# A change to a kernel

A Trainium2 kernel in raw Bass. Each change is traced through the code before it is run; then its result is given, and at the end why.

## The inputs

From the reference program:

~~~python
D_MODEL = 1024
BATCH = 1
SEQ = 256
DEPTH = 2
GRID_W = 64
CTX_LEN = 256
HEAD_DIM = 64
MIX_WIDTH = D_MODEL
A_HEADS = 6
A_KV = 2
A_WINDOW = 128
A_BLOCK = 128
B_HEADS = 4
B_KV = 2
B_BLOCK = 128
C_HEADS = 6
NA_KH = 8
NA_KW = 16
D_FF = 2816
ROPE_THETA = 10000.0
EPS = 1e-6
N_MOD = 9
NEG = -1e30
KV_WIDTHS = (A_KV, A_KV, B_KV, B_KV, C_HEADS, C_HEADS)
W_IN_COLS = MIX_WIDTH + sum(KV_WIDTHS) * HEAD_DIM
DEPTH_2 = 1
RWKV_HEADS = 8
RWKV_HEAD_DIM = 64
RWKV_DIM = RWKV_HEADS * RWKV_HEAD_DIM
RWKV_W_LORA = 64
RWKV_A_LORA = 64
RWKV_G_LORA = 128
RWKV_GN_EPS = 64e-5
MLA_HEADS = 8
MLA_Q_LORA = 256
MLA_KV_LORA = 128
MLA_NOPE_DIM = 64
MLA_ROPE_DIM = 32
MLA_V_DIM = 64
MLA_DIM = MLA_HEADS * MLA_V_DIM
ROPE_BASE = 10000.0
DIFF_HEADS = 4
DIFF_QK_DIM = 64
DIFF_V_DIM = 2 * DIFF_QK_DIM
DIFF_DIM = DIFF_HEADS * DIFF_V_DIM
REL_BUCKETS = 32
REL_MAX_DISTANCE = 128
CONV_WIDTH = 3
N_BRANCHES = 3
Q_BLOCK = 128
NORM_EPS = 1e-6
MLA_COLS = MLA_Q_LORA + MLA_KV_LORA + MLA_ROPE_DIM
def setup_inputs(seed=0):
    out = dict(first_inputs(seed))
    for name, value in second_inputs(seed + 1).items():
        if name != "x":
            out[name + "_2"] = value
    return out
def setup_inputs(seed=0):
    import zlib
    import numpy as np
    out = dict(_drawn_inputs(seed))
    spreads = {}
    factors = {'norm_ffn1': 8.0,
     'norm_mix': 8.0,
     'q_norm_glob': 8.0,
     'k_norm_glob': 8.0,
     'sink_win': 8.0,
     'rpb_nbr': 8.0,
     'norm_ffn2': 8.0,
     'b_gate_2': 2.699,
     'rwkv_w2_2': 38.654,
     'rwkv_a0_2': 5.447,
     'rwkv_k_k_2': 22.506,
     'rwkv_k_a_2': 3.374,
     'rwkv_ln_w_2': 16.006,
     'rwkv_ln_b_2': 36.051,
     'mla_q_norm_2': 8.0,
     'mla_kv_norm_2': 7.249,
     'diff_subln_2': 12.447,
     'ffn_conv_b_2': 13.861,
     'norm_ffn_2': 5.307}
    for name, (base, spread) in spreads.items():
        noise = np.random.default_rng([zlib.crc32(name.encode()), seed]).standard_normal(out[name].shape)
        drawn = base * np.exp(spread * noise) if base else spread * noise
        out[name] = jnp.asarray(drawn.astype(out[name].dtype))
    for name, factor in factors.items():
        out[name] = (out[name] * factor).astype(out[name].dtype)
    return out
~~~

## The kernel

This version passes the check below. Parts that the changes do not touch are left out, as marked.

~~~python
import numpy as np
import concourse.bass as bass
from concourse import mybir
from concourse.alu_op_type import AluOpType as ALU
F32 = mybir.dt.float32
F32R = mybir.dt.float32r
I32 = mybir.dt.int32
ACT = mybir.ActivationFunctionType
AX = mybir.AxisListType
P = 128
D = 1024
KC = D // P
S = 256
# ... lines 14 to 30 left out
MH = 8
MN, MR = 64, 32
# ... lines 33 to 38 left out
MLA_SCALE = (MN + MR) ** -0.5
# ... lines 40 to 111 left out
def const_columns():
# ... lines 113 to 124 left out
    c.add("rope_sign", 1)
# ... lines 126 to 137 left out
def constants():
# ... lines 139 to 175 left out
    put("rope_sign", np.where(p % 32 < 16, -1.0, 1.0)[:, None])
# ... lines 177 to 215 left out
def panel_array(name, inp):
# ... lines 217 to 253 left out
    if kind == "mla_in":
        cq = pairs(tiles(w2[:, rw:rw + 256]))
        kr = [rw + 384 + i for i in range(32)]
        swapped = kr[16:] + kr[:16]
        return np.concatenate([cq, pairs(tiles(w2, [rw + 256 + i for i in range(128)]
# ... lines 259 to 274 left out
def lay_out(inp):
# ... lines 276 to 314 left out
    uq = np.asarray(inp["mla_w_uq_2"][0]).reshape(2, P, MH, MN + MR).transpose(1, 0, 2, 3)
    half = MR // 2
    uq = np.concatenate([uq, uq[..., MN + half:], uq[..., MN:MN + half]], 3)
    ukv = np.asarray(inp["mla_w_ukv_2"][0]).reshape(P, MH, 2, MN).transpose(0, 2, 1, 3)
    small = np.concatenate([
        uq.reshape(P, -1), ukv.reshape(P, -1),
# ... lines 321 to 333 left out
SM_UQ, SM_UKV = 0, 2 * MH * P
SM_WA = SM_UKV + 2 * MH * MN
# ... lines 336 to 340 left out
    def after(self, *marks):
        for m in marks:
            if m is None:
                continue
            if isinstance(m, list):
                self.after(*m)
                continue
            sem, value = m
            if self.seen.get(sem.name, 0) < value:
                self.q.wait_ge(sem, value)
                self.seen[sem.name] = value
    def do(self, instruction):
        self.n += 1
        instruction.then_inc(self.sem, 1)
        return (self.sem, self.n)
# ... lines 356 to 370 left out
class Stream:
# ... lines 372 to 381 left out
        self.slot, self.there, self.before = {}, {}, {}
# ... lines 383 to 400 left out
        before = self.before[kind][n.base]
# ... lines 402 to 416 left out
        before = None
# ... lines 418 to 444 left out
    def split(self, ph, j):
# ... lines 446 to 451 left out
        a.activation(self.hi[to][:, 0:n], raw[:, 0:n], ACT.Copy).then_inc(self.s_hi, 1)
# ... lines 453 to 455 left out
    def split_piece(self, ph, k, piece):
# ... lines 457 to 460 left out
        if piece == 0:
# ... lines 462 to 464 left out
            self.first_half = a.do(a.q.activation(self.hi[to][:, cols], self.raw[slot][:, cols], ACT.Copy))
        elif piece == 2:
            a.q.activation(self.hi[to][:, cols], self.raw[slot][:, cols], ACT.Copy).then_inc(self.s_hi, 1)
# ... lines 468 to 479 left out
    def split_hi(self, ph, k, i):
# ... lines 481 to 486 left out
        r = a.q.activation(self.hi[to][:, cols], self.raw[slot][:, cols], ACT.Copy)
# ... lines 488 to 505 left out
        after = PHASES[k + 1] if k + 1 < len(PHASES) else None
# ... lines 507 to 577 left out
def build(nc, ins, out):
    class e:
        pass
    e.T = Engine(nc, nc.tensor, "pe_done")
# ... lines 582 to 618 left out
    def cst(name, width=P, k=0):
        o = CC.at[name] + k
        if o >= CC.kept:
            return tables[0][:, o - tables[1]:o - tables[1] + width]
        return const[:, o:o + width]
# ... lines 624 to 668 left out
        for hh in range(6):
# ... lines 670 to 872 left out
    def norm(streams, coeff, then, twice=False, rd=None):
# ... lines 874 to 919 left out
        def wide_hi(g, par, marks):
# ... lines 921 to 926 left out
            return [act.do(act.q.activation(wide(to_hi, g), by_two(sil[par][:, :]), ACT.Copy))]
# ... lines 928 to 932 left out
        before = None
# ... lines 934 to 985 left out
    def finish_hidden(n, dst, sq0):
        def finish(m, par, G):
            k = Count(sq0 + m.base, m.step, m.reg)
            act.q.wait_ge(st.s_ev, G.plus(1))
            act.q.activation(dst[0][:, at(m), 0:n], prod[par][:, 0:n], ACT.Copy).then_inc(s_hh, 1)
# ... lines 991 to 1040 left out
    def residual(m, bank, n, gate, off=0):
# ... lines 1042 to 1092 left out
        for hh in range(DH):
# ... lines 1094 to 1113 left out
    for l in range(L1):
# ... lines 1115 to 1235 left out
        def tile_out(kind, c, n, j, bank, done):
            def evacuate():
                act.after(done)
                if kind == "v":
                    r = act.do(act.q.activation(v_feat[:, :], bank[:, :], ACT.Copy))
                elif (kind, c) in squares:
                    gain, t = ("q_gain", qT) if kind == "q" else ("k_gain", kT)
                    act.do(act.q.activation(squares[kind, c][:, 0:n], bank[:, 0:n], ACT.Square))
                    r = act.do(act.q.activation(t[:, c, 0:n], bank[:, 0:n], ACT.Copy, scale=vcol((gain, l))))
                elif kind == "q":
                    r = act.do(act.q.activation(qT[:, c, 0:n], bank[:, 0:n], ACT.Copy, scale=HD ** -0.5))
                else:
                    r = act.do(act.q.activation(kT[:, c, :], bank[:, :], ACT.Copy))
# ... lines 1249 to 1252 left out
        def v_turn(c):
# ... lines 1254 to 1260 left out
            def evacuate():
                act.after(done)
                prepared["v", c] = bank_free[j] = act.do(act.q.activation(
                    vt[:, :, c * P:(c + 1) * P], bank[:, :].rearrange("p (t c) -> p t c", t=4), ACT.Copy))
# ... lines 1265 to 1471 left out
        copied = [None]
        def transposes(i, s):
# ... lines 1474 to 1476 left out
            pe.after(m["norm"], copied[0])
# ... lines 1478 to 1489 left out
            copied[0] = act.do(act.q.activation(dst, src, ACT.Copy))
            m["copied"] = copied[0]
        def values(i):
# ... lines 1493 to 1498 left out
            pe.after(prepared["v", kc], marks[i]["copied"], quads_done.get(quad - 1))
# ... lines 1500 to 1505 left out
        def split_y(i):
# ... lines 1507 to 1511 left out
            hi = act.do(act.q.activation(y_hi[:, c, col], banks[5][:, 0:S], ACT.Copy))
# ... lines 1513 to 1563 left out
    for engine in (pe, act, dve):
# ... lines 1565 to 1613 left out
    trig = place("trig", [P, 2, S], trig_at)
# ... lines 1615 to 1628 left out
    cq, ckv = gates_at(12, 2), gates_at(14, 1)[:, 0, :]
    rp = slice(64, 96)
    krr = gates_at(15, 2)
# ... lines 1632 to 1647 left out
            for kc in range(2 * q, 2 * q + 2):
                pe.after(ready[kc])
                for b in range(2):
                    r = three(side_target(0, b), tile_of(slot, b * KC + kc), chunk_of(u_one, kc, 0, S), kc == 0, kc == KC - 1)
        for kc in range(4 * (q % 2), 4 * (q % 2) + 4) if n else ():
            if name == "diff_in" and k >= 4:
                w = (whi[slot][:, kc * 256:(kc + 1) * 256], wlo[slot][:, kc * 256:(kc + 1) * 256])
                r = three(side_target(n, b), chunk_of(u_one, kc, b * P, b * P + P), w, kc == 0, kc == KC - 1)
            else:
                r = three(side_target(n, b), tile_of(slot, b * KC + kc), chunk_of(u_one, kc, 0, S), kc == 0, kc == KC - 1)
        if q == 3:
            r.then_inc(st.s_pe, 1)
    def side_evac(n):
        name, k = side_list[n]
        act.q.wait_ge(st.s_pe, PHASE[name].first + k + 1)
        if name == "rwkv_in":
            for b in range(2):
                c = RWKV_ORDER[2 * k + b]
                buf = shift[(2 * k + b) % 4]
                act.after(mixed.get(RWKV_ORDER[2 * k + b - 4]) if k >= 2 else None)
                copied = act.do(act.q.activation(buf[:, 1:S + 1], side_target(n, b), ACT.Copy))
                r = act.q.activation(mix[:, c, :], side_target(n, b), ACT.Copy, scale=rest_mu[:, c:c + 1])
                if b == 0:
                    scaled = act.do(r)
                    dve.after(copied, scaled)
                else:
                    r.then_inc(s_side, 1)
                    dve.after(copied, (s_side, n + 1))
                mixed[c] = dve.do(dve.q.scalar_tensor_tensor(out=mix[:, c, :], in0=buf[:, 0:S], scalar=vcol("mu", c),
                                                             in1=mix[:, c, :], op0=ALU.mult, op1=ALU.add))
            return
        if name == "diff_in":
            if k >= 4:
                r = act.q.activation(gates_at(2 * k, 2),
                                     banks[6 + n % 2][:, :].rearrange("p (t c) -> p t c", t=2), ACT.Copy)
            else:
                dst, c = (qd, 2 * k) if k < 2 else (kd, 2 * k - 4)
                for b in range(2):
                    r = act.q.activation(dst[:, c + b, :], side_target(n, b), ACT.Copy,
                                         scale=HD ** -0.5 if k < 2 else 1.0)
        elif name == "mla_in" and k == 0:
            for b in range(2):
                r = act.q.activation(cq[:, b, :], side_target(n, b), ACT.Copy)
        elif name == "mla_in":
            act.q.activation(ckv[:, :], side_target(n, 0), ACT.Copy)
            for x in range(2):
                r = act.q.activation(krr[rp, x, :], side_target(n, 1)[64 + 32 * x:96 + 32 * x, :], ACT.Copy)
        else:
            for b in range(2):
                c = 2 * GATE_ORDER[k] + b
                act.after(gates_free[c])
                r = act.q.activation(gates_at(c, 1)[:, 0, :], side_target(n, b), ACT.Identity, bias=vcol("b_gate_2", c))
        r.then_inc(s_side, 1)
    def side_panels():
        for n in range(len(side_list)):
            for q in range(4):
                side_quarter(n, q)
                if q == 0 and n >= 1:
                    side_flush(n)
                name, k = side_list[n + 1] if n + 1 < len(side_list) else ("branch", 0)
                if n < 16:
                    if q == 0 and n > 0:
                        st.split(PHASE[name], Count(k))
                else:
                    for piece in ((0,), (1, 2), (3,), ())[q]:
                        st.split_piece(PHASE[name], k, piece)
                yield
        side_flush(len(side_list))
    def side_flush(n):
        if side_at[0] < n:
            side_evac(n - 1)
            side_at[0] = n
    side = side_panels()
    def dense(quarters):
        for _ in range(quarters):
            next(side, None)
            side_quarters[0] += 1
    def side_done(name, k):
        n = side_list.index((name, k))
        assert side_at[0] > n, (name, k)
# ... lines 1728 to 1733 stand in the diff
        z = dve.do(dve.q.tensor_copy(ang, prow[rp, :]))
        dve.after(z)
        z = dve.do(dve.q.tensor_scalar(ang, ang, cst("inv_freq", 1)[rp], None, ALU.mult))
        dve.after(z)
        z = dve.do(dve.q.tensor_scalar(turns, ang, float(np.float32(1 / (2 * np.pi))), ROUND, ALU.mult, ALU.add))
        dve.after(z)
        z = dve.do(dve.q.tensor_scalar(turns, turns, ROUND, None, ALU.subtract))
        yield
        for part_of_turn in TWO_PI:
            dve.after(z)
            z = dve.do(dve.q.scalar_tensor_tensor(out=ang, in0=turns, scalar=-part_of_turn, in1=ang, op0=ALU.mult, op1=ALU.add))
        dve.after(z)
        pi = float(np.nextafter(np.float32(np.pi), np.float32(0)))
        z = dve.do(dve.q.tensor_scalar(ang, ang, pi, -pi, ALU.min, ALU.max))
        dve.after(z)
        z = dve.do(dve.q.scalar_tensor_tensor(out=cos_t, in0=ang, scalar=-1.0, in1=ang, op0=ALU.mult, op1=ALU.min))
        dve.after(z)
        yield dve.do(dve.q.tensor_scalar(cos_t, cos_t, float(np.pi / 2), None, ALU.add))
    for i in range(4):
        dense(2)
        x2 = scaled_rows("norm_final", [], range(2 * i, 2 * i + 2))
    dense(1)
    act.after(mixed[12], mixed[13])
    m1 = act.do(act.q.activation(mix[:, 13, :], mix[:, 13, :], ACT.Sigmoid))
    m0 = act.do(act.q.activation(mix[0:64, 12, :], mix[0:64, 12, :], ACT.Tanh))
    dense(2)
    pe.after(m0, mixed[12], wag_ready, (s_side, 1), x2[-1])
    for c in range(4):
        z = pe.q.matmul(banks[c][:, 0:S], wag[0:64, c * P:(c + 1) * P], mix[0:64, 12, :], start=True, stop=True)
    zdone = pe.do(z)
    for c in range(4):
        z = pe.q.matmul(banks[4 + c // 2][:, (c % 2) * S:(c % 2 + 1) * S], wag[64:128, c * P:(c + 1) * P], mix[64:128, 12, :], start=True, stop=True)
    adone = pe.do(z)
    act.after(zdone)
    for c in range(4):
        sg = act.do(act.q.activation(dec[:, c, :], banks[c][:, 0:S], ACT.Sigmoid, bias=vcol("w0", c)))
    dve.after(sg)
    z0 = dve.do(dve.q.memset(W1[:, 0, :], 1.0))
    z1 = dve.do(dve.q.memset(Pb[:, :, :, 0:1], 1.0))
    dve.after(z0)
    for c in range(4):
        for k in range(NCH):
            scanned = dve.do(dve.q.tensor_tensor_scan(Pb[:, c, k, 1:CH + 1], W1[:, 0, :], dec[:, c, k * CH:(k + 1) * CH],
                                                      0.0, ALU.mult, ALU.add))
    act.after(adone)
    for c in range(4):
        ag = act.do(act.q.activation(aa[:, c, :], banks[4 + c // 2][:, (c % 2) * S:(c % 2 + 1) * S],
                                       ACT.Sigmoid, bias=vcol("a0", c)))
    dense(2)
    pe.after(sg, m1)
    for c in range(4):
        z = pe.q.matmul(banks[c][:, 0:S], wag[:, 512 + c * P:512 + (c + 1) * P], mix[:, 13, :], start=True, stop=True)
    gdone = pe.do(z)
    act.after(gdone)
    for c in range(4):
        gg_done = act.do(act.q.activation(gg[:, c, :], banks[c][:, 0:S], ACT.Copy))
    dve.after(*[mixed[c] for c in range(4, 8)])
    for c in range(4):
        kk0 = dve.do(dve.q.tensor_scalar(kk[:, c, :], K_[:, c, :], vcol("k_k", c), None, ALU.mult))
    dve.after(ag)
    for c in range(4):
        t = dve.do(dve.q.tensor_scalar(bonus[:, c, :], aa[:, c, :], -1.0, vcol("k_a", c), ALU.add, ALU.mult))
    dve.after(t)
    kp = dve.do(dve.q.scalar_tensor_tensor(out=flat4(K_), in0=flat4(bonus[:, :, :]), scalar=1.0, in1=flat4(K_),
                                           op0=ALU.add, op1=ALU.mult))
    act.after(scanned, z1)
    passed = Pb[:, :, :, 1:CH + 1].rearrange("p c k t -> p (c k) t")
    grown = act.do(act.q.activation(dec[:, :, :].rearrange("p c (k t) -> p (c k) t", k=NCH), passed, ACT.Exp,
                                    scale=float(np.exp(-0.5))))
    act.after(grown)
    faded = act.do(act.q.activation(passed, passed, ACT.Exp, scale=-float(np.exp(-0.5))))
    lv = vcol("lambda", 0, 4 * HD).rearrange("p (a b d) -> p a b d", a=2, b=2)
    t = dve.do(dve.q.tensor_tensor(lamt[:, :].rearrange("p (a d) -> p a d", a=2), lv[:, :, 0, :], lv[:, :, 1, :], ALU.mult))
    dve.after(t)
    lam_sums = dve.do(dve.q.tensor_reduce(out=lam[:, 0:2], in_=lamt[:, :].rearrange("p (a d) -> p a d", a=2), axis=AX.X,
                                          op=ALU.add))
    act.after(kk0)
    sqk = act.do(act.q.activation(flat4(vT[:, :, :]), flat4(kk[:, :, :]), ACT.Square))
    act.after(lam_sums)
    lam_exp = act.do(act.q.activation(lam[:, 0:2], lam[:, 0:2], ACT.Exp))
# ... lines 1814 to 1914 left out
                    z = pe.q.matmul(banks[at_bank[c]][halves[hp], k * 2 * CH:(k + 1) * 2 * CH], part(src, c + off, k, hp),
                                    AR[halves[hp], c, k, :, :].rearrange("p a t -> p (a t)"), start=True, stop=True)
            z = pe.do(z)
            dve.after(z, tab2_ready)
            dve.after(gdone, *[mixed[x] for x in range(14)])
            mn_done = dve.do(dve.q.tensor_tensor(CP[i][:, c, :, :, :].rearrange("p k a t -> p k (a t)"),
                                                 banks[at_bank[c]][:, :].rearrange("p (k n) -> p k n", k=NCH),
                                                 mask, ALU.mult))
            masked_products.append(mn_done)
    dve.after(lam_exp)
    t = dve.do(dve.q.tensor_tensor(lam[:, 2:3], lam[:, 1:2], lam[:, 0:1], ALU.subtract))
    dve.after(t)
    lam_ready = dve.do(dve.q.tensor_scalar(lam[:, 3:4], lam[:, 2:3], -LAMBDA_INIT, None, ALU.add))
    betaT, kapT = kk, R
    id64 = [cst("ident")[halves[hp], 64 * hp:64 * hp + 64] for hp in range(2)]
    dense(1)
    pe.after(mn_done, tab2_ready)
    for i, (src, dst) in enumerate(((aa[:, :, :], betaT[:, :, :]), (K_, kapT), (V_, vT[:, :, :]))):
        z = both(lambda c, k, hp: pe.q.matmul(bank16(2 * i, c, k, hp), src[halves[hp], c, k * CH:(k + 1) * CH], id64[hp],
                                              start=True, stop=True))
        act.after(z, mn_done)
        for j in range(2):
            trd = act.do(act.q.activation(flat4(dst)[:, 512 * j:512 * j + 512], banks[2 * i + j][:, :], ACT.Copy))
    Tm, Xm, Mm = aa, dec, V_
    dve.after(trd)
    ident_rows = cst("ident64", CH).rearrange("p (o n) -> p o n", o=1).to_broadcast([P, 16, CH])
    def v16(t):
        return t.rearrange("p c (k t) -> p (c k) t", k=NCH)
    MabT = CP[0][:, :, :, 0, :].rearrange("p c k t -> p (c k) t")
    def masked(n):
        lev = cst("level", CH, n * CH).rearrange("p (o n) -> p o n", o=1).to_broadcast([P, 16, CH])
        return dve.do(dve.q.tensor_tensor(v16(Mm), MabT, lev, ALU.mult))
    def products(first_bank, left, right):
        for c in range(4):
            for k in range(NCH):
                for hp in range(2):
                    z = pe.q.matmul(bank16(first_bank, c, k, hp), part(left, c, k, hp), right(c, k, hp), start=True, stop=True)
        return pe.do(z)
    mask_done = masked(0)
    dve.after(mask_done)
    e1 = dve.do(dve.q.tensor_tensor(v16(TT[:, :, :]), ident_rows, v16(Mm), ALU.subtract))
    dense(2)
    pe.after(mask_done, trd)
    mt = products(4, Mm, lambda c, k, hp: cst("ident64", CH)[halves[hp], :])
    dve.after(mt, e1)
    mask_done = masked(1)
    for j in range(2):
        rows8 = cst("ident64", CH).rearrange("p (o n) -> p o n", o=1).to_broadcast([P, 8, CH])
        level_added = dve.do(dve.q.tensor_tensor(v16(Tm[:, :, :])[:, 8 * j:8 * j + 8, :], rows8,
                                                 banks[4 + j][:, :].rearrange("p (x t) -> p x t", t=CH), ALU.subtract))
    dense(2)
    pe.after(e1)
    for n in range(1, 6):
        final = n == 5
        pe.after(mask_done, level_added)
        mt = products(0, Mm, lambda c, kk_, hp: part(Tm, c, kk_, hp))
        act.after(mt)
        act.do(act.q.activation(flat4(Xm[:, :, :])[:, 0:512], banks[0][:, :], ACT.Copy))
        mt_copied = act.do(act.q.activation(flat4(Xm[:, :, :])[:, 512:1024], banks[1][:, :], ACT.Copy))
        if not final:
            dve.after(mt)
            mask_done = masked(n + 1)
        dense(1)
        pe.after(mt_copied)
        if not final:
            products(2, TT, lambda c, kk_, hp: part(Xm, c, kk_, hp))
        tmt = products(4, Xm, lambda c, kk_, hp: part(TT, c, kk_, hp))
        dve.after(tmt)
        for t_, first_bank in ((Tm, 2), (TT, 4))[final:]:
            for j in range(2):
                cols = slice(512 * j, 512 * j + 512)
                level_added = dve.do(dve.q.tensor_tensor(flat4(t_[:, :, :])[:, cols], flat4(t_[:, :, :])[:, cols],
                                                         banks[first_bank + j][:, :], ALU.subtract))
        if n == 1:
            turn_angles = angles()
            next(turn_angles)
        elif n == 2:
            angles_ready = next(turn_angles)
        elif n == 3:
            act.after(angles_ready)
# ... lines 1995 to 2000 stand in the diff
    YT = K_
    smalls_at = common_at + 8192
    smalls = place("uq_ukv", [P, SM_WA], smalls_at)
    assert smalls_at + 4 * SM_WA <= smalls_at + 14336
    s_small = nc.alloc_semaphore("uq_ukv_loaded")
    pool.after(tmt, mt_copied, level_added)
    pool.q.dma_start(smalls[:, :], ins["small"][:, 0:SM_WA]).then_inc(s_small, 16)
    sm_ready = (s_small, 16)
    rest_of_map(map_ready, (2, 3))
    dve.after(level_added)
    state = dve.do(dve.q.memset(St[:, :, :], 0.0))
    pe.after(level_added, state)
    act.after(level_added)
    def heads(fn):
        for c in range(4):
            for hp in range(2):
                r = fn(c, hp)
        return pe.do(r)
    def col4(b, c, hp):
        return banks[b][halves[hp], c * CH:(c + 1) * CH]
    latent_spread = place("latent_spread", [P, 4, P], smalls_at + 12288)
    latent_squares = [sil[1][:, 0:S], sil[1][:, S:2 * S], sil[0][:, S:2 * S]]
    latent_done = {}
    def latent_norm():
        act.after(side_done("mla_in", 0), side_done("mla_in", 1))
        for i in range(2):
            act.do(act.q.activation(latent_squares[i], cq[:, i, :], ACT.Square))
        sq = act.do(act.q.activation(latent_squares[2], ckv[:, :], ACT.Square))
        yield
        pe.after(sq)
        for t in range(2):
            for i in range(2):
                pe.q.matmul(banks[4][:, t:t + 1], latent_squares[i][:, t * P:(t + 1) * P], cst("ones", 1), start=(i == 0), stop=(i == 1))
        for t in range(2):
            z = pe.q.matmul(banks[4][:, 2 + t:3 + t], latent_squares[2][:, t * P:(t + 1) * P], cst("ones", 1), start=True, stop=True)
        z = pe.do(z)
        act.after(z)
        act.do(act.q.activation(latent_roots[:, 0:2], banks[4][:, 0:2], ACT.Sqrt, bias=cst("eps", 1), scale=1.0 / (2 * P)))
        z = act.do(act.q.activation(latent_roots[:, 2:4], banks[4][:, 2:4], ACT.Sqrt, bias=cst("eps", 1), scale=1.0 / P))
        dve.after(z)
        z = dve.do(dve.q.reciprocal(latent_roots[:, 0:4], latent_roots[:, 0:4]))
        dve.after(z, side_done("mla_in", 1), trig_ready)
        for i in range(4):
            spread_done = dve.do(dve.q.tensor_scalar(latent_spread[:, i, :], cst("ident"), latent_roots[:, i:i + 1], None, ALU.mult))
        yield
        pe.after(spread_done)
        z = pe.do(pe.q.matmul(banks[5][:, :], cst("ones"), latent_spread[:, :, :].rearrange("p a b -> p (a b)"), start=True, stop=True))
        z1 = dve.do(dve.q.tensor_tensor(krr[rp, 0, :], krr[rp, 0, :], cos_t, ALU.mult))
        z2 = dve.do(dve.q.tensor_tensor(krr[rp, 1, :], krr[rp, 1, :], sin_t, ALU.mult))
        dve.after(z)
        for i in range(2):
            dve.do(dve.q.scalar_tensor_tensor(out=cq[:, i, :], in0=cq[:, i, :], scalar=query_gain[:, i:i + 1],
                                              in1=banks[5][:, 0:S], op0=ALU.mult, op1=ALU.mult))
        latent_done["latents"] = dve.do(dve.q.scalar_tensor_tensor(
            out=ckv[:, :], in0=ckv[:, :], scalar=vcol("mla_kv_norm"), in1=banks[5][:, S:2 * S], op0=ALU.mult, op1=ALU.mult))
        latent_done["turned"] = z2
        yield
    latent = latent_norm()
    ycopied = None
    for k in range(NCH):
        def w1(c, hp):
            pe.q.matmul(col4(0, c, hp), CP[1][halves[hp], c, k, 0, :], part(vT, c, k, hp), start=True, stop=False)
            return pe.q.matmul(col4(0, c, hp), AR[halves[hp], c, k, 0, :], St[halves[hp], c, :], start=False, stop=True)
        z = heads(w1)
        act.after(z)
        z = act.do(act.q.activation(W1[:, :, :].rearrange("p c t -> p (c t)"), banks[0][:, 0:256], ACT.Copy, scale=-1.0))
        dense(1)
        pe.after(z)
        z = heads(lambda c, hp: pe.q.matmul(col4(1, c, hp), part(TT, c, k, hp), W1[halves[hp], c, :], start=True, stop=True))
        act.after(z)
        ud = act.do(act.q.activation(U[:, :, :].rearrange("p c t -> p (c t)"), banks[1][:, 0:256], ACT.Copy))
        dense(1)
        pe.after(ud)
        def new_state(c, hp):
            pe.q.matmul(col4(3, c, hp), part(betaT, c, k, hp), U[halves[hp], c, :], start=True, stop=False)
            return pe.q.matmul(col4(3, c, hp), kapT[halves[hp], c, k * CH:(k + 1) * CH], part(vT, c, k, hp),
                               start=False, stop=True)
        ns = heads(new_state)
        pe.after(ycopied)
        def outputs(c, hp):
# ... lines 2081 to 2093 left out
        ycopied = act.do(act.q.activation(YT[:, :, k * CH:(k + 1) * CH],
                                          banks[2][:, 0:256].rearrange("p (c t) -> p c t", c=4), ACT.Copy))
# ... lines 2096 to 2104 left out
    def split_to(hi, lo, src, *marks):
        act.after(*marks)
        z = act.do(act.q.activation(hi, src, ACT.Copy))
# ... lines 2108 to 2157 left out
    Q = place("mla_q", [P, MH, S], q_at)
    K2 = place("mla_k", [P, MH, S], q_at + 8192)
    vm = place("mla_v", [P, 2, 512], CP_at - 4096)
    assert q_at + 16384 <= CP_at - 4096 and attn_at + 16384 + 3072 + 2048 <= trig_at
    def causal_attention(name, units, score, prepare, n_maps, pv, stat, free, probs, probs_t, twin, before):
# ... lines 2163 to 2207 left out
        def transposes(i):
            qt = units[i][-1]
            pe.after(mk[i]["norm"], turned_free.get("copied"))
            for t in range(qt + 1):
                r = pe.q.transpose(banks[0][:, t * P:(t + 1) * P], probs[i % N_PROBS][:, 0, t * P:(t + 1) * P], cst("ident"))
            mk[i]["transposed"] = pe.do(r)
            pair = i // 2
            act.after(mk[i]["transposed"], mk[2 * (pair - 2) + 1]["pv"] if pair >= 2 else None)
            mk[i]["copied"] = turned_free["copied"] = act.do(act.q.activation(
                probs_t[pair % 2][:, 0:qt + 1, qt * P:(qt + 1) * P],
                banks[0][:, 0:(qt + 1) * P].rearrange("p (t q) -> p t q", t=qt + 1), ACT.Copy))
        def values(i):
            if units[i][-1] == 0:
                return
            pair = i // 2
            bank = banks[1][:, 0:S]
            pe.after(mk[i]["copied"], mk[i - 1]["copied"], turned_free.get("read"))
            r = pv(units[i], probs_t[pair % 2], bank)
            mk[i]["pv"] = pe.do(r)
            if name == "diff":
                for t in range(2):
                    gates_free[8 + 2 * (pair // 2) + t] = mk[i]["pv"]
            free[pair] = turned_free["read"] = finish_head(name, units[i], bank, mk[i]["pv"])
        scores(0)
        for i in range(len(units) + 3):
            if n_maps == 1 and i + 1 < len(units):
                scores(i + 1)
            if i < len(units):
                exponentials(i)
            if 1 <= i <= len(units):
                normalise(i - 1)
            if 2 <= i < len(units) + 2:
                transposes(i - 2)
            if i >= 3:
                values(i - 3)
            yield
            if n_maps == 2 and i + 1 < len(units):
                scores(i + 1)
    turned_free = {"copied": rwkv_out["centred"], "read": rwkv_out["centred"]}
    def finish_head(name, uu, bank, mark):
        if name == "diff":
            act.after(mark)
            return act.do(act.q.activation(diff_out[:, uu[0], :], bank[:, 0:S], ACT.Copy))
        hh = uu[0]
        rows_ = halves[hh % 2]
        dve.after(mark, rwkv_out["done"])
        t = dve.do(dve.q.tensor_copy(o_hi[1][rows_, hh // 2, :], bank[rows_, 0:S]))
        dve.after(t)
        return dve.do(dve.q.tensor_tensor(o_lo[1][rows_, hh // 2, :], bank[rows_, 0:S],
                                          o_hi[1][rows_, hh // 2, :].bitcast(F32), ALU.subtract))
    def diff_score(uu, m, bank):
        hh, qt = uu
        return pe.q.matmul(bank[:, 0:(qt + 1) * P], qd[halves[m], hh, qt * P:(qt + 1) * P],
                           kd[halves[m], hh, 0:(qt + 1) * P], start=True, stop=True)
    def diff_prepare(uu, m, bank):
        hh, qt = uu
        w = (qt + 1) * P
        dve.after(rel_ready[hh])
        return dve.do(dve.q.tensor_tensor(bank[:, 0:w], bank[:, 0:w], rel[:, hh, qt * P:qt * P + w], ALU.add))
    def diff_pv(uu, pt, bank):
        hh, _ = uu
        pe.q.matmul(bank[:, 0:S], vd(0, hh), pt[:, 0, :], start=True, stop=False)
        return pe.q.matmul(bank[:, P:S], vd(1, hh), pt[:, 1, P:S], start=False, stop=True)
    uq = smalls[:, SM_UQ:SM_UKV].rearrange("p (k h c) -> p k h c", k=2, h=MH)
    ukv = smalls[:, SM_UKV:SM_WA].rearrange("p (x n) -> p x n", x=2)
    mla_ready = {}
    def mla_inputs():
        dve.after(rwkv_out["done"], latent_done["turned"])
        kr_done = dve.do(dve.q.tensor_tensor(
            K2[rp, :, :], krr[rp, 0:1, :].to_broadcast([32, MH, S]), krr[rp, 1:2, :].to_broadcast([32, MH, S]), ALU.add))
        pe.after(latent_done["latents"], sm_ready, rwkv_out["spread_read"])
        act.after(rwkv_out["done"])
        for t in range(2):
            z = pe.q.matmul(banks[2 + t][:, :], ckv[:, t * P:(t + 1) * P], ukv[:, 1, :], start=True, stop=True)
        z = pe.do(z)
        act.after(z)
        for t in range(2):
            mla_ready["v"] = act.do(act.q.activation(vm[:, t, :], banks[2 + t][:, :], ACT.Copy))
        yield
        qfree = [mla_ready["v"], mla_ready["v"]]
        dve.after(kr_done)
        for hh in range(MH):
# ... lines 2290 to 2308 stand in the diff
    def diff_norm():
        act.after(*heads_done, mla_ready["all"])
        dve.after(*heads_done, mla_ready["all"])
        t = act.do(act.q.activation(diff_squares[:, :, :], diff_out[:, :, :], ACT.Square))
        gain = dve.do(dve.q.tensor_scalar(lam[:, 0:1], vcol("subln"), 1.0 - LAMBDA_INIT, None, ALU.mult))
        yield
        pe.after(mla_ready["all"])
        z = token_sums(diff_squares, t, banks[2], cst("ones", 1))
        act.after(z)
        z = act.do(act.q.activation(roots[:, 0:8], banks[2][:, 0:8], ACT.Sqrt, bias=cst("sub_eps", 1), scale=1.0 / P))
        dve.after(z)
        z = dve.do(dve.q.reciprocal(roots[:, 0:8], roots[:, 0:8]))
        rows = diff_squares[:, :, :].rearrange("p c (t f) -> p (c t) f", f=P)
        dve.after(z)
        z = dve.do(dve.q.tensor_copy(rows, roots[:, 0:8].rearrange("p (a o) -> p a o", o=1).to_broadcast([P, 8, P])))
        yield
        z = feature_spread(rows, z, 2)
        dve.after(z, gain)
        for i in range(2):
            t = dve.do(dve.q.scalar_tensor_tensor(out=diff_out[:, 2 * i:2 * i + 2, :], in0=diff_out[:, 2 * i:2 * i + 2, :],
                                                  scalar=lam[:, 0:1], in1=banks[2 + i][:, :].rearrange("p (c t) -> p c t", c=2),
                                                  op0=ALU.mult, op1=ALU.mult))
        yield
        rwkv_out["diff"] = split_to(o_hi[2][:, :, :], o_lo[2][:, :, :], diff_out[:, :, :], t)
        yield
    def mla_score(uu, m, bank):
        hh, qt = uu
        pe.after(mla_ready[hh], mla_ready["v"])
        return pe.q.matmul(bank[:, 0:(qt + 1) * P], Q[0:96, hh, qt * P:(qt + 1) * P], K2[0:96, hh, 0:(qt + 1) * P],
                           start=True, stop=True)
    def mla_prepare(uu, m, bank):
        hh, qt = uu
        return dve.do(dve.q.tensor_tensor(bank[:, qt * P:(qt + 1) * P], bank[:, qt * P:(qt + 1) * P], cst("causal"), ALU.add))
    def mla_pv(uu, pt, bank):
        hh, _ = uu
        rows_ = halves[hh % 2]
        pe.q.matmul(bank[rows_, 0:S], vm[:, 0, hh * HD:(hh + 1) * HD], pt[:, 0, :], start=True, stop=False)
        return pe.q.matmul(bank[rows_, P:S], vm[:, 1, hh * HD:(hh + 1) * HD], pt[:, 1, P:S], start=False, stop=True)
    diff_free, mla_free, last_of = {}, {}, {}
    pe.after(side_done("diff_in", 5), latent_done["latents"], scan_over)
    dve.after(lam_ready, scan_over)
    act.after(scan_over)
    diff_units = [(hh, qt) for hh in range(DH) for qt in range(2)]
    diff_heads = causal_attention("diff", diff_units, diff_score, diff_prepare, 2, diff_pv, diff_stat, diff_free,
                                  diff_probs, diff_probs_t, last_of, {})
    builder = None
    for i in range(len(diff_units)):
        next(diff_heads)
        if i == 0:
            dense(2)
        if builder is None:
            if next(epilogue, "over") == "over":
                builder = mla_inputs()
        if builder is not None:
            next(builder, None)
        dense(1 + i % 2 + (i == 1))
    mla_units = [(hh, qt) for hh in range(MH) for qt in range(2)]
    mla_heads = causal_attention("mla", mla_units, mla_score, mla_prepare, 1, mla_pv, mla_stat, mla_free,
                                 mla_probs, mla_probs_t, {}, last_of)
    tail = None
    for i in range(len(mla_units) + 3):
        next(mla_heads, None)
        next(diff_heads, None)
        if i == 3:
            heads_done = list(diff_free.values())
        if tail is None and next(builder, "over") == "over" and i >= 3:
            gates_free.update({c: mla_ready["all"] for c in range(12, 17)})
            tail = diff_norm()
        if tail is not None:
            next(tail, None)
        dense(1 if i < 3 else 2)
    dense(4 * len(side_list))
    assert tail is not None and next(tail, None) is None and "diff" in rwkv_out
    mla_ends = [list(mla_free.values())]
    pe.after(rwkv_out["done"], rwkv_out["diff"], last_of["exp"], (s_side, len(side_list)))
    act.after((s_side, len(side_list)))
    s_br = nc.alloc_semaphore("branch_merged")
    def branch_multiply(par, part, slot):
        for b in (0, 2, 1):
            if b == 1 and mla_ends:
# ... lines 2389 to 2447 left out
    def up_evac(m, par, G, done):
# ... lines 2449 to 2452 left out
        for b in range(2):
            act.q.activation(cu[par][:, b, 2:S + 2], banks[2 * par + b][:, 0:S], ACT.Copy)
# ... lines 2455 to 2474 left out
    def up_hidden(m, par):
        k = Count(h0 + m.base, m.step, m.reg)
        act.q.wait_ge(s_cp, m.plus(1))
        act.q.activation(hid2[0][:, at(m), :], prod[par][:, 0:S], ACT.Copy).then_inc(s_hh, 1)
# ... lines 2479 to 2504 left out
        add_square(at(m), S, count=Count(q0 + m.base, m.step, m.reg))
# ... lines 2506 to 2527 left out
~~~

## The check

Each version is built for the chip and then run in the instruction-level simulator with its race detector on. The run must end, and the outputs must be finite and agree with the reference within bounds. A version can fail by a data race, a semaphore race, a deadlock, NaN or inf, wrong values, a read of memory that it has not written, or a refusal by the build. The simulator fills memory that was never written with NaN and refuses most reads of bytes that still belong to an earlier tile.

## Change 1, to the kernel above

~~~diff
--- before.py
+++ after.py
@@ -1728,6 +1728,7 @@
         return (s_side, n + 1)
     R, K_, V_ = mix[:, 0:4, :], mix[:, 4:8, :], mix[:, 8:12, :]
     cos_t, sin_t = [trig[rp, i, :] for i in range(2)]
+    swapped_sin = trig[96:128, 1, :]
     turns, ang = cos_t, sin_t
     def angles():
         dve.after(pr_ready)
@@ -1995,6 +1996,8 @@
             trig_done = [act.do(act.q.activation(cos_t, cos_t, ACT.Sin)), act.do(act.q.activation(sin_t, ang, ACT.Sin))]
         elif n == 4:
             dve.after(*trig_done)
+            trig_copied = dve.do(dve.q.tensor_scalar(swapped_sin, sin_t, cst("rope_sign", 1)[rp], None, ALU.mult))
+            dve.after(trig_copied)
             trig_ready = dve.do(dve.q.tensor_scalar(sin_t, sin_t, cst("rope_sign", 1)[rp], None, ALU.mult))
             dve.do(dve.q.tensor_scalar(query_gain[:, :], vcol("mla_q_norm", 0, 2), MLA_SCALE, None, ALU.mult))
         dense(2)
@@ -2290,19 +2293,23 @@
             bank = banks[2 + hh % 2]
             pe.after(qfree[hh % 2])
             for i in range(2):
-                pe.q.matmul(bank[0:96, 0:S], uq[:, i, hh, 0:96], cq[:, i, :], start=(i == 0), stop=(i == 1))
-            for i in range(2):
-                pe.q.matmul(bank[rp, S:2 * S], uq[:, i, hh, 96:128], cq[:, i, :], start=(i == 0), stop=(i == 1))
-            zq = pe.do(pe.q.matmul(bank[0:64, S:2 * S], ukv[:, 0, hh * MN:(hh + 1) * MN], ckv[:, :], start=True, stop=True))
+                zq = pe.q.matmul(bank[:, 0:S], uq[:, i, hh, :], cq[:, i, :], start=(i == 0), stop=(i == 1))
+            if hh % 2 == 0:
+                zq = pe.q.matmul(bank[:, S:2 * S], ukv[:, 0, hh * MN:(hh + 2) * MN], ckv[:, :], start=True, stop=True)
+            zq = pe.do(zq)
             act.after(zq)
-            act.do(act.q.activation(Q[0:64, hh, :], bank[0:64, 0:S], ACT.Copy))
-            a2 = act.do(act.q.activation(K2[0:64, hh, :], bank[0:64, S:2 * S], ACT.Copy))
+            copied = act.do(act.q.activation(Q[0:64, hh, :], bank[0:64, 0:S], ACT.Copy))
+            if hh % 2 == 0:
+                copied = key_copied = act.do(act.q.activation(K2[0:64, hh, :], bank[0:64, S:2 * S], ACT.Copy))
             dve.after(zq, mla_ready.get(hh - 2))
+            if hh % 2 == 0:
+                next_key = dve.do(dve.q.tensor_copy(K2[0:64, hh + 1, :], bank[64:128, S:2 * S]))
             d1 = dve.do(dve.q.tensor_tensor(Q[rp, hh, :], bank[rp, 0:S], cos_t, ALU.mult))
-            d2 = dve.do(dve.q.tensor_tensor(krr[rp, hh % 2, :], bank[rp, S:2 * S], sin_t, ALU.mult))
+            d2 = dve.do(dve.q.tensor_tensor(krr[rp, hh % 2, :], bank[96:128, 0:S], swapped_sin, ALU.mult))
             dve.after(d1, d2)
             d3 = dve.do(dve.q.tensor_tensor(Q[rp, hh, :], Q[rp, hh, :], krr[rp, hh % 2, :], ALU.add))
-            mla_ready[hh] = qfree[hh % 2] = [a2, d3]
+            qfree[hh % 2] = [copied, d3]
+            mla_ready[hh] = [copied, key_copied, next_key, d3]
             yield
         mla_ready["all"] = [zq] + qfree
     diff_squares = place("diff_squares", [P, DH, S], smalls_at + 4096)
~~~

### Trace

**Step 1. The hunks in order.**
- Hunk 1 adds the view `swapped_sin = trig[96:128, 1, :]`, which is 32 partitions by 256 columns of the existing `trig` tile.
- Hunk 2, at `n == 4` of the level loop, adds a DVE `tensor_scalar` from `sin_t` (partitions 64-95) into `swapped_sin` (96-127), and a wait on it.
- Hunk 3, in `mla_inputs`, touches banks 2 and 3, `uq`, `ukv`, `Q`, `K2`, `krr`, `qfree` and `mla_ready`. One 128-column query matmul pair replaces two pairs. Keys are made two heads at a time on even `hh`. The odd head's key rows are copied by DVE. The rotated half is now read at partitions 96-127 of columns 0:S.

**Step 2. Are the contents of `swapped_sin` right?** `trig_done` holds both Sin activations, and `dve.after(*trig_done)` stands before the new instruction, so `sin_t` holds the raw sine. The new line multiplies it by `cst("rope_sign", 1)[rp]`. Row 96+r therefore receives sin[r]·sign(64+r), with sign -1 for r<16 and +1 otherwise. `dve.after(trig_copied)` then precedes the in-place `sin_t` multiply. Had the copy come after that multiply, the sign would have been applied twice; it comes before. The stored numbers equal the final `sin_t`, 32 partitions higher.

**Step 3. Are the operands of that instruction legal?** The tensor input and the pointer scalar both start at partition 64. The output starts at 96 and spans 32 partitions. The Trainium skill's VectorE page asks two SBUF inputs to start in one quadrant, and these do; an output in another quadrant than the last output's only makes the instruction held.

**Step 4. Can rows 96-127 of `trig` hold something else?** `trig` is `place("trig", [P, 2, S], trig_at)`, so it covers all 128 partitions for 2048 bytes. The printed assertion keeps `attn_at + 16384 + 3072 + 2048 <= trig_at`. Rows 64-95 of the same bytes must already survive from `angles()` to the last head, so a full-height tile laid over them would break the old code as well. A tile on rows 96-127 alone could sit in left-out lines 1615-1628, and nothing printed shows one. The new write comes at n=4, after `angles` has written the same columns from n=1 on, so earlier readers of those bytes had longer to finish, though their waits are not all printed. This stays a small residual doubt.

**Step 5. Query matmul, by hand.** In `lay_out`, `uq` holds 64+32 columns and then 16+16 swapped ones, 128 per head. The view is `"p (k h c) -> p k h c"` over 2·8·128 = 2048 columns, hence c=128. `bank[:, 0:S]` receives nope in rows 0-63, rope in 64-95 and the swapped rope in 96-127, which were formerly placed at `bank[rp, S:2 * S]`. With i=0 start and i=1 stop, 256 columns take 1 KiB of the bank. Stationary width 128 and moving width 256 are legal.

**Step 6. Key matmul and the accumulate bits.** On hh=0 the slice is `ukv[:, 0, 0:128]`; on hh=2 it is 128:256; on hh=6 it is 384:512, the end of 8·64. `ukv` is transposed to (x, head, n), so x=0 gives keys, head hh in rows 0-63 and hh+1 in rows 64-127. Its `start=True` clears bits over the whole bank, including columns 0:S. Does that spoil the query sum? The PSUM page says bits are cleared and data are not, and the query group has ended with `stop=True`. No later matmul adds to it, so the sum stands.

**Step 7. The mark `zq`.** On even heads the last instruction is the key matmul; on odd heads it is query i=1. `zq = pe.do(zq)` attaches the increment to that one. The TensorE page states that matmuls finish in program order, so one mark covers the group. ACT and DVE both wait on `zq`.

**Step 8. Do ACT and DVE collide in one bank?** The PSUM page makes any pair of engines on one bank and quadrant an error, reads included. ACT reads `bank[0:64, 0:S]` and `bank[0:64, S:2 * S]`, quadrants 0 and 1. DVE reads `bank[64:128, S:2 * S]`, `bank[rp, 0:S]` and `bank[96:128, 0:S]`, quadrants 2 and 3. The sets are disjoint. Meanwhile PE may write the other of banks 2 and 3.

**Step 9. Bank reuse.** hh=2 rewrites bank 2 after `qfree[0] = [copied, d3]` of hh=0. On even heads `copied` is reassigned to the key copy, ACT's last read. `d3` has a higher count on the DVE queue than `next_key`, d1 and d2, and the DVE FIFO finishes them in order; in addition `dve.after(d1, d2)` stands before d3. hh=3 waits on hh=1's pair for bank 3. Heads 0 and 1 wait for `mla_ready["v"]`, ACT's last read of both banks.

**Step 10. `next_key` operands and destination.** `tensor_copy(K2[0:64, hh + 1, :], bank[64:128, S:2 * S])` is 64 partitions from PSUM, start 64, to SBUF, start 0, with one PSUM input. Both starts are on quadrant boundaries; the Trainium skill states no rule against this move. Those `K2` bytes were formerly written by ACT. Is DVE ordered behind the earlier users of that region? DVE has waited on `rwkv_out["done"]`, and on `zq`, whose PE queue waited on `mla_ready["v"]`, an ACT mark issued after ACT's own wait on the same completion. Earlier ACT and PE work is thereby behind it.

**Step 11. Readers of `K2`.** `mla_score` waits on `mla_ready[hh]`. For hh=1 that list is `[copied, key_copied, next_key, d3]`: query copy of head 1, both key marks set on hh=0 and still bound, and d3. Rows 0-63 of `K2[:, 1]` are covered by `next_key`, rows 64-95 by `kr_done`, awaited on the DVE queue before head 0. Head 7 uses marks from head 6 likewise. Nothing is read before being written.

**Step 12. `d2` and `krr`.** Inputs are PSUM at 96 and SBUF `swapped_sin` at 96, with the output at `krr[rp, hh % 2, :]` at 64. The result equals the old one row for row. On hh=2 slot 0 is overwritten after `mla_ready.get(0)`, which includes d3 of head 0. For hh=0 and 1 `.get` gives None, which `after` skips; nested lists are handled by its recursion.

**Step 13. End of phase and cycles.** `mla_ready["all"] = [zq] + qfree` covers PE's last read of `uq`, and both banks through `copied` and `d3`, before `diff_squares` and bank 2 are reused. Every new wait names an instruction already emitted, and the waits run PE to ACT/DVE and back to a later PE group, so no new cycle forms.

**Step 14. Weighing.** No fault follows from the printed lines. The riskiest new access is the DVE write of `K2[0:64, hh + 1, :]` read by PE, closed by `mla_ready[hh] = [copied, key_copied, next_key, d3]`. The remaining doubt is an unseen user of `trig` rows 96-127. The forecast is that the version passes.

Verdict before the run: it passes the check (chance of passing: 90 in 100).

### Result

The version passed the check. It also gave the right result on a Trainium2 chip.

## Why change 1 passed

A near version failed with a data race:

~~~text
PsumBankConflict: PSUM bank conflict (core 0): DVE READ(bank1) and the earlier Activation READ(bank1) both use PSUM bank 2, partitions 64-95, and nothing orders them: the earlier instruction is Activation instruction #1046 and engine DVE is only synchronized with Activation instructions through #1039.
Prior Instruction I-14374 : ACT Activation out=[dt.float32@mla_k_14059_set+256:[[2048, 64], [1, 256]]] in=[dt.float32@bank1_set+65792:[[1024, 64], [1, 256]], 0, 1, 0] func=ActivationFunctionType.Copy  update:S[act_done]++1
[cut]
~~~

From that version to this one:

~~~diff
--- before.py
+++ after.py
@@ -2301,7 +2301,8 @@
             copied = act.do(act.q.activation(Q[0:64, hh, :], bank[0:64, 0:S], ACT.Copy))
             if hh % 2 == 0:
-                for x in range(2):
-                    copied = keys_copied = act.do(act.q.activation(K2[0:64, hh + x, :], bank[64 * x:64 * x + 64, S:2 * S], ACT.Copy))
+                copied = key_copied = act.do(act.q.activation(K2[0:64, hh, :], bank[0:64, S:2 * S], ACT.Copy))
             dve.after(zq, mla_ready.get(hh - 2))
+            if hh % 2 == 0:
+                next_key = dve.do(dve.q.tensor_copy(K2[0:64, hh + 1, :], bank[64:128, S:2 * S]))
             d1 = dve.do(dve.q.tensor_tensor(Q[rp, hh, :], bank[rp, 0:S], cos_t, ALU.mult))
             d2 = dve.do(dve.q.tensor_tensor(krr[rp, hh % 2, :], bank[96:128, 0:S], swapped_sin, ALU.mult))
@@ -2309,5 +2310,5 @@
             d3 = dve.do(dve.q.tensor_tensor(Q[rp, hh, :], Q[rp, hh, :], krr[rp, hh % 2, :], ALU.add))
             qfree[hh % 2] = [copied, d3]
-            mla_ready[hh] = [copied, keys_copied, d3]
+            mla_ready[hh] = [copied, key_copied, next_key, d3]
             yield
         mla_ready["all"] = [zq] + qfree
~~~

The easiest break was a PSUM bank conflict between ACT and DVE. Both engines wait on `zq`; DVE's other wait, `mla_ready.get(hh - 2)`, names only marks of earlier heads, so nothing orders a head's ACT copies against its DVE reads of the same bank.

The code stays safe by splitting partitions. ACT reads `bank[0:64, 0:S]` and, on even heads, `bank[0:64, S:2 * S]`. DVE reads the upper rows: `bank[64:128, S:2 * S]`, `bank[rp, 0:S]` and `bank[96:128, 0:S]`. The PSUM page of the Trainium skill counts conflicts by bank and 32-partition quadrant, reads against reads included, and lets different quadrants run together.

The near version had ACT copy both key halves. The message's ACT instruction reads at offset 65792 = 64·1024 + 256, that is partition 64, column 256, and writes `mla_k` at +256, head 1. That is the x = 1 copy on hh = 0. The conflict is a DVE read in partitions 64-95, with DVE synchronized only through ACT #1039 against #1046. The DVE instruction is not named; `d1`, reading `bank[rp, 0:S]`, is likely. Different columns did not help.

Moving that copy to DVE as `next_key` puts all upper-half reads on one queue. `mla_ready[hh] = [copied, key_copied, next_key, d3]` then makes the score matmul wait for the moved write.

The trace in hindsight. Step 8 decided it: ACT in quadrants 0 and 1, DVE in 2 and 3, the split that the near version broke. Step 11 closes the moved key write for its readers. Step 4 rested on left-out lines, since a tile on rows 96-127 of `trig` could stand there unseen; the pass found no harm from one in the simulator, and the chip's right result agrees. The 64-to-0 partition move in step 10, for which the trace found no stated rule against it, was accepted by the build and gave right values on the chip.

To carry over. When a packed matmul output is evacuated by ACT and DVE after one shared wait, list the bank and 32-partition quadrants each engine reads; disjoint columns in a shared quadrant do not prevent a conflict.
